# A change to a kernel

A Trainium2 kernel in Tile for eight cores. Each change is traced through the code before it is run; then its result is given, and at the end why.

## The inputs

From the reference program:

~~~python
D_MODEL = 1024
BATCH = 1
SEQ = 512
DEPTH = 2
HEAD_DIM = 64
ROPE_THETA = 10000.0
GRID_W = 64
EPS = 1e-6
NEG_INF = -1e30
A_HEADS = 8
A_KV_HEADS = 2
A_BLOCK = 128
LRU_WIDTH = 512
LRU_BLOCKS = 8
LRU_BLOCK_W = LRU_WIDTH // LRU_BLOCKS
LRU_C = 8.0
CONV_W = 4
CONV_LEFT = 2
C_HEADS = 8
C_KV_HEADS = 2
C_HALF_WINDOW = 128
C_BLOCK = 128
D_PATTERNS = ((128, 1), (512, 4), (2048, 16))
D_GROUPS = 3
D_HEADS = 4
D_BLOCK = 64
N_BRANCH = 4
MLP_HIDDEN = 4 * D_MODEL
IN_SIZES = (
    A_HEADS * HEAD_DIM, A_KV_HEADS * HEAD_DIM, A_KV_HEADS * HEAD_DIM,
    LRU_WIDTH, LRU_WIDTH,
    C_HEADS * HEAD_DIM, C_KV_HEADS * HEAD_DIM, C_KV_HEADS * HEAD_DIM,
    D_GROUPS * D_HEADS * HEAD_DIM, D_GROUPS * D_HEADS * HEAD_DIM, D_GROUPS * D_HEADS * HEAD_DIM,
    N_BRANCH * D_MODEL,
)
N_IN = sum(IN_SIZES)
kernel_name = "hybrid_parallel_gated_encoder"
_drawn_inputs = setup_float32
def setup_float32(seed: int = 0) -> dict:
    key = jax.random.key(0)
    ks = jax.random.split(key, 20)
    f32 = jnp.float32
    def nrm(k, shape, scale):
        return jax.random.normal(k, shape, f32) * scale
    a0 = jax.random.uniform(ks[9], (DEPTH, 2, LRU_WIDTH), f32, 0.9, 0.999)
    p = a0 ** (1.0 / LRU_C)
    lru_lambda = jnp.log(p) - jnp.log1p(-p)
    return {
        "x": nrm(ks[0], (BATCH, SEQ, D_MODEL), 1.0),
        "norm_mix_g": 1.0 + nrm(ks[1], (DEPTH, D_MODEL), 0.02),
        "w_in": nrm(ks[2], (DEPTH, D_MODEL, N_IN), D_MODEL ** -0.5),
        "gate_bias": nrm(ks[3], (DEPTH, N_BRANCH, D_MODEL), 0.02),
        "qk_norm_g": 1.0 + nrm(ks[4], (DEPTH, 2, HEAD_DIM), 0.02),
        "conv_w": nrm(ks[5], (DEPTH, CONV_W, LRU_WIDTH), CONV_W ** -0.5),
        "conv_b": nrm(ks[6], (DEPTH, LRU_WIDTH), 0.02),
        "lru_gate_w": nrm(ks[7], (DEPTH, 2, 2, LRU_BLOCKS, LRU_BLOCK_W, LRU_BLOCK_W), LRU_BLOCK_W ** -0.5),
        "lru_gate_b": nrm(ks[8], (DEPTH, 2, 2, LRU_WIDTH), 0.02),
        "lru_lambda": lru_lambda,
        "sink_logit": nrm(ks[10], (DEPTH, C_HEADS), 1.0),
        "w_proj_a": nrm(ks[11], (DEPTH, A_HEADS * HEAD_DIM, D_MODEL), (A_HEADS * HEAD_DIM) ** -0.5),
        "w_proj_b": nrm(ks[12], (DEPTH, LRU_WIDTH, D_MODEL), LRU_WIDTH ** -0.5),
        "w_proj_c": nrm(ks[13], (DEPTH, C_HEADS * HEAD_DIM, D_MODEL), (C_HEADS * HEAD_DIM) ** -0.5),
        "w_proj_d": nrm(ks[14], (DEPTH, D_HEADS * HEAD_DIM, D_MODEL), (D_HEADS * HEAD_DIM) ** -0.5),
        "w_out": nrm(ks[15], (DEPTH, D_MODEL, D_MODEL), D_MODEL ** -0.5),
        "norm_mlp_g": 1.0 + nrm(ks[16], (DEPTH, D_MODEL), 0.02),
        "w_mlp1": nrm(ks[17], (DEPTH, D_MODEL, MLP_HIDDEN), D_MODEL ** -0.5),
        "w_mlp2": nrm(ks[18], (DEPTH, MLP_HIDDEN, D_MODEL), MLP_HIDDEN ** -0.5),
        "norm_final_g": 1.0 + nrm(ks[19], (D_MODEL,), 0.02),
    }
def setup_float32(seed=0):
    import zlib
    import numpy as np
    out = dict(_drawn_inputs(seed))
    spreads = {}
    factors = {'gate_bias': 8.0,
     'qk_norm_g': 8.0,
     'lru_gate_b': 8.0,
     'sink_logit': 8.0,
     'norm_final_g': 2.871}
    for name, (base, spread) in spreads.items():
        noise = np.random.default_rng([zlib.crc32(name.encode()), seed]).standard_normal(out[name].shape)
        drawn = base * np.exp(spread * noise) if base else spread * noise
        out[name] = __import__('jax').numpy.asarray(drawn.astype(out[name].dtype))
    for name, factor in factors.items():
        out[name] = (out[name] * factor).astype(out[name].dtype)
    return out
def setup_inputs():
    return {k: jnp.asarray(v).astype(jnp.bfloat16) for k, v in setup_float32(0).items()}
~~~

## The kernel

This version passes the check below. Parts that the changes do not touch are left out, as marked.

~~~python
import numpy as np
import ml_dtypes
import concourse.bass as bass
from concourse import mybir
BF = mybir.dt.bfloat16
F32 = mybir.dt.float32
ALU = mybir.AluOpType
AF = mybir.ActivationFunctionType
AX = mybir.AxisListType
GROUPS = [list(range(8))]
CORES = ("core_a", "core_b", "hbm")
NEG = -1e30
EPS = 1e-6
I0 = (0, 16, 48, 64)
VEC = dict(gbias=0, qkg=8, convw=10, convb=18, lgb=20, lam=24)
NVEC = 26
def input_shard_spec():
    return {
        "x": (None, CORES, None),
        "gate_bias": (None, None, CORES),
        "conv_w": (None, None, CORES),
        "conv_b": (None, CORES),
# ... lines 23 to 33 left out
def _rope(pos, dim):
    inv = 10000.0 ** (-np.arange(0, dim, 2, dtype=np.float64) / dim)
    ang = pos.astype(np.float64)[:, None] * inv[None, :]
    return np.cos(ang).T, np.sin(ang).T
# ... lines 38 to 40 left out
    cc, cs = _rope(t % 64, 32)
    sc, ss = _rope(t, 64)
# ... lines 43 to 46 left out
    def qk(c, s):
        return np.stack([np.concatenate([c * 0.125, c], 0), np.concatenate([s * 0.125, s], 0)], 1)
# ... lines 49 to 58 left out
        pc, ps = s_c[:, tt], s_s[:, tt]
# ... lines 60 to 62 left out
    def rot(kind):
        m = np.zeros((64, 64))
        if kind == "a":
            pairs = [(o + u, o + 16 + u) for o in (0, 32) for u in range(16)]
        else:
            pairs = [(u, 32 + u) for u in range(32)]
        for x1, x2 in pairs:
            m[x2, x1] = -1.0
            m[x1, x2] = 1.0
        return m
# ... lines 73 to 79 left out
    def neg(valid):
        return np.where(valid, 0.0, NEG)
# ... lines 82 to 94 left out
def kernel(tc, ins, outs):
# ... lines 96 to 98 left out
    V, S, G, T = nc.vector, nc.scalar, nc.gpsimd, nc.tensor
# ... lines 100 to 103 left out
    cpool = tc.tile_pool(name="const", bufs=1)
    wpool = tc.tile_pool(name="weights", bufs=1)
    apool = tc.tile_pool(name="acts", bufs=1)
    pmm = tc.tile_pool(name="pmm", bufs=4, space=bass.MemoryType.PSUM)
    pbig = tc.tile_pool(name="pbig", bufs=2, space=bass.MemoryType.PSUM)
    E = mybir.EngineType
    order = tc.manual_schedule(engines={E.SP, E.Activation, E.PE, E.DVE})
    ppar = T.partition_id() % 2
    with cpool as cp, wpool as wp, apool as ap, pmm as pm, pbig as pb, order:
        def ct(shape, dt, name):
            return cp.tile(list(shape), dt, name=name)
        def mm(shape=(128, 512), dt=F32, name="mm"):
            return pm.tile(list(shape), dt, name=name, tag="mm")
        def big():
            return pb.tile([128, 2, 512], F32, name="sbig", tag="sbig")
        def at(shape, dt, name, tag=None, bufs=None):
            return ap.tile(list(shape), dt, name=name, tag=tag or name, **({"bufs": bufs} if bufs else {}))
        def dep(later, first):
            tc.add_manual_dep(later.ins, first.ins.name, mybir.DependencyInfo(
                mybir.DependencyClass.Sync, mybir.DependencyReason.DATA), reason="pace loads")
# ... lines 124 to 128 left out
        S.dma_start(out=mats[:], in_=tabs["mats"][:, :, :])
# ... lines 130 to 132 left out
        ident, _, blk, _, _, r_s = (mats[:, j, :] for j in range(6))
        W = []
        w_in = ins["w_in"]
        for l in range(2):
            W.append({
                "in": wp.tile([128, 8, 1600], BF, name=f"win{l}"),
                "ab": wp.tile([128, 8, 128], BF, name=f"wab{l}"),
                "cd": wp.tile([128, 8, 128], BF, name=f"wcd{l}"),
            })
        hd, kv, dh, gd = pid * 64, (pid // 4) * 64, (pid // 2) * 64, pid * 128
        GATE = [(1088 + 128 * b, 128, 4864 + 1024 * b, gd) for b in range(4)]
        WIN = [
# ... lines 145 to 154 left out
        def queue_in(l, a=0, b=None):
            wv = w_in[l].rearrange("(k p) c -> p k c", p=128)
            for dst, n, base, step in WIN[a:b]:
                pend.append((W[l]["in"][:, :, dst:dst + n], wv[:, :, bass.ds(step + base, n)]))
        def queue_proj(l):
            for key, lo, nm in (("ab", 0, "w_proj_a"), ("ab", 64, "w_proj_b"), ("cd", 0, "w_proj_c")):
                pend.append((W[l][key][lo:lo + 64, :, :], ins[nm][l].rearrange("(r p) c -> p r c", p=64)))
            pend.append((W[l]["cd"][64:128, 0:4, :], ins["w_proj_d"][l].rearrange("(r p) c -> p r c", p=64)))
        def queue_rest(l):
            wo = wp.tile([128, 8, 1024], BF, name="wo", tag="wo")
            w1 = wp.tile([128, 8, 512], BF, name="w1", tag="w1")
            w2 = wp.tile([128, 4, 1024], BF, name="w2", tag="w2")
            for t, nm, step in ((wo, "w_out", 2), (w1, "w_mlp1", 4), (w2, "w_mlp2", 2)):
                src = ins[nm][l].rearrange("(k p) c -> p k c", p=128)
                for k in range(0, t.shape[1], step):
                    pend.append((t[:, k:k + step, :], src[:, k:k + step, :]))
            W[l].update(wo=wo, w1=w1, w2=w2)
        def load(n, after=None):
            for j in range(min(n, len(pend))):
                dst, src = pend.pop(0)
                d = nc.sync.dma_start(out=dst, in_=src)
                if after is not None and j == 0:
                    dep(d, after)
# ... lines 178 to 191 left out
        def vload(key, off, n, src, lo=0, hi=128):
            r0 = VEC[key] + off
            pend.append((vraw[r0:r0 + n, lo:hi], src))
        def vecs(key, n):
            return vec[:, VEC[key]:VEC[key] + n]
# ... lines 197 to 208 left out
        gw = ct([128, 2, 2, 128], BF, "gw")
        G.memset(gw[:], 0.0)
        tab_a = ct([128, 2, 512], F32, "tab_a")
        tab_c = ct([128, 2, 512], BF, "tab_c")
        tk0 = ct([128, 2, 4, 64], BF, "tk0")
        par = pid % 2
        td = ct([128, 4, 256], BF, "td")
# ... lines 216 to 239 left out
        def col(val, name):
            t = ct([128, 1], F32, name)
            V.memset(t[:], val)
            return t
        tiny = col(1e-30, "tiny")
        lnhalf = col(float(np.log(0.5)), "lnhalf")
        qz = [ct([128, 256], BF, f"qz{g}") for g in range(2)]
# ... lines 247 to 251 left out
        sink = ct([128, 2], F32, "sink")
        lgbh = ct([128, 4], F32, "lgbh")
        gbh = ct([128, 8], F32, "gbh")
        sp4 = ct([128, 2], F32, "sp4")
        sp4n = ct([128, 2], F32, "sp4n")
        sp8n = ct([128, 2], F32, "sp8n")
        dg = ct([128, 2, 2, 128], BF, "dg")
        convw, convb, qkg = vecs("convw", 8), vecs("convb", 2), vecs("qkg", 2)
# ... lines 260 to 284 left out
        def exchange(dst_all, parts):
            with tc.collective(replica_groups=GROUPS, shared_outs=dst_all, sems=len(parts)) as cc:
                incs = []
                for j, (dst, src, kw) in enumerate(parts):
                    incs.append(cc.remote_dma_broadcast_einops(dst, src, remote_sem=cc.sems[j], **kw))
                for j, (dst, src, kw) in enumerate(parts):
                    cc.wait_inc(cc.sems[j], incs[j], acquire=[dst])
        def warm(n):
            ps = mm(name="warm")
            for _ in range(n):
                T.matmul(ps[:], ident, mats[:, 0:4, :], start=True, stop=True)
        REP = dict(repeat="R p f -> S p R f")
        REPK = dict(repeat="R p k t -> S p k R t")
        HALF = (slice(0, 256), slice(256, 512))
        KO = [(c, i, 4 * (i // 2) + 2 * c + i % 2) for c in range(2) for i in range(4)]
        def sumsq(x, parts):
            ssq = at([128, 2], F32, "ssq")
            for c, sl in enumerate(parts):
                junk = at([128, 512], BF, "junk", tag="sq")
                S.activation(junk[:, sl], x[:, sl], AF.Square, accum_out=ssq[:, c:c + 1])
            ps = mm((128, 1), F32, "ps_ssq")
            for c in range(len(parts)):
                T.matmul(ps[:], pair[:], ssq[:, c:c + 1], start=(c == 0), stop=(c == len(parts) - 1))
            return ps
        def rstd_of(x, parts=HALF):
            ps = sumsq(x, parts)
            ms = at([128, 1], F32, "ms")
            V.tensor_scalar(ms[:], ps[:], EPS, None, op0=ALU.add)
            r = at([128, 1], F32, "rstd")
            G.tensor_tensor(r[:], ms[:], mhalf[:], op=ALU.pow)
            return r
        mhalf = col(-0.5, "mhalf")
        def hq(t, c):
            return t[:, 2 * c:2 * c + 2, :].rearrange("p q (h t) -> p h q t", h=2)
        def chunk_t(x, c, j, l, dt, idm):
            pt = mm((128, 2, 128), dt, "pt")
            for q in range(2):
                T.transpose(pt[:, q, :], x[:, 256 * c + 128 * q:256 * c + 128 * q + 128], idm)
            src = pt[:].rearrange("p q (h t) -> p h q t", h=2)
            g = gains[:, j, l, :, 2 * c:2 * c + 2].unsqueeze(3).broadcast_to([128, 2, 2, 64])
            return src, g
        def v4(t):
            return t.rearrange("p (h q) t -> p h q t", h=2)
# ... lines 328 to 384 left out
        ACT_ONLY = {mybir.EngineType.Activation}
        L, R = slice(0, 64), slice(64, 128)
        def layer(l, x):
# ... lines 388 to 396 left out
            warm(3)
            def pace(n, ins_):
                load(n, ins_)
            def proj(c0, n, name, src=None):
                ps = mm((n, 512), F32, name)
                for c, i, k in KO:
                    T.matmul(ps[:], win[:, k, c0:c0 + n], hn[c][:, i, :], start=(c == 0 and i == 0), stop=(c == 1 and i == 3))
                return ps
            def proj_par(c0, n, name):
                ps = mm((n, 256), F32, name)
                for c, i, k in KO:
                    mv = hn[c][:, i, :].rearrange("p (i b q) -> p q b i", b=2, q=2)[:, bass.ds(ppar, 1)].rearrange("p q b i -> p (q b) i")
                    T.matmul(ps[:], win[:, k, c0:c0 + n], mv, start=(c == 0 and i == 0), stop=(c == 1 and i == 3))
                return ps
            def accum(ps, c0, src, cs, first, last, n=128):
                for c in cs:
                    for i in range(4):
                        k = 4 * (i // 2) + 2 * c + i % 2
                        T.matmul(ps[:], win[:, k, c0:c0 + n], src[c][:, i, :], start=(first and c == 0 and i == 0), stop=(last and c == 1 and i == 3))
            psa = mm(name="qka")
            accum(psa, 0, hn, (0, 1), True, False)
            for c in range(2):
                V.tensor_tensor(hn[c], hn[c], rbc.unsqueeze(1).broadcast_to([128, 4, 512]), op=ALU.mult)
            bxy, qkc = mm(name="bxy"), mm(name="qkc")
            accum(bxy, 256, hn, (0,), True, False)
            accum(qkc, 128, hn, (0,), True, False)
            accum(bxy, 256, hn, (1,), False, True)
            accum(qkc, 128, hn, (1,), False, True)
            V.tensor_copy(xpad[L, 2:514], bxy[L, :])
            S.activation(xpad[R, 0:512], bxy[L, :], AF.Copy)
            yv = at([128, 512], BF, "yv")
            V.tensor_copy(yv[R, :], bxy[R, :])
            y2 = at([128, 512], BF, "y2")
            gy = y2
            G.tensor_tensor(y2[R], yv[R], yv[R], op=ALU.mult)
            G.tensor_scalar(y2[R], y2[R], 0.044715, 1.0, op0=ALU.mult, op1=ALU.add)
            G.tensor_tensor(y2[R], y2[R], yv[R], op=ALU.mult)
            def rope(ps, cs, sn, outs_):
                n, f = ps.shape[0], ps.shape[1]
                t = at([n, f], BF, "re", bufs=3)
                S.activation(t[:], ps[:], AF.Copy)
                a1 = at([n, f], BF, "rope1", bufs=2)
                G.tensor_tensor(a1[:], t[:], cs, op=ALU.mult)
                def turn():
                    pr = mm((n, f), F32, "rot")
                    T.matmul(pr[:], r_s[0:n, 0:n], t[:], start=True, stop=True)
                    def fin():
                        a2_ = at([n, f], BF, "rope2")
                        V.tensor_tensor(a2_[:], pr[:], sn, op=ALU.mult)
                        res = []
                        for nm, sl in outs_:
                            if isinstance(nm, str):
                                o = at([sl.stop - sl.start, f], BF, nm)[:]
                            else:
                                o = nm[sl, :]
                            V.tensor_tensor(o, a1[sl, :], a2_[sl, :], op=ALU.add)
                            res.append(o)
                        return res
                    return fin
                return turn
            accum(psa, 0, hl, (0,), False, False)
            psc = mm(name="conv")
            for t in range(2):
                T.matmul(psc[:], dg[:, l, t, :], xpad[:, t:t + 512], start=(t == 0), stop=(t == 1))
            turn = rope(qkc, tab_c[:, 0, :], tab_c[:, 1, :], [("qc", L), ("kc", R)])
            xc = at([128, 512], BF, "xc")
            S.activation(xc[L, :], psc[L, :], AF.Identity, bias=convb[L, l:l + 1])
            V.tensor_scalar(xc[R, ::-1], psc[R, :], convb[R, l:l + 1], None, op0=ALU.add)
            accum(psa, 0, hl, (1,), False, True)
            psg = []
            for g in range(2):
                ps = mm(name="lg")
                T.matmul(ps[:], gw[:, l, g], xc[:], start=True, stop=True)
                psg.append(ps)
            def tanh_g(g):
                tg = at([128, 512], F32, f"tg{g}")
                S.activation(tg[:], psg[g][:], AF.Tanh, scale=0.5, bias=lgbh[:, 2 * l + g:2 * l + g + 1])
                return tg
            sq = at([128, 512], BF, "sq")
            S.activation(sq[:], psa[:], AF.Square)
            th0 = tanh_g(0)
            fin = turn()
            qc, kc = fin()
            ty = at([128, 512], F32, "lru_t")
            S.activation(ty[:], th0[:], AF.Tanh, scale=sp4[:, l:l + 1], bias=sp4[:, l:l + 1])
            a2 = at([128, 512], F32, "lru_a2")
            S.activation(a2[:], th0[:], AF.Exp, scale=sp8n[:, l:l + 1], bias=sp8n[:, l:l + 1])
            V.scalar_tensor_tensor(a2[:], a2[:], 1.0, ty[:], op0=ALU.add, op1=ALU.mult)
            qs = at([128, 512], F32, "qs")
            S.activation(qs[:], psa[:], AF.Copy, scale=qkg[:, l:l + 1])
            th1 = tanh_g(1)
            t1 = at([128, 512], F32, "t1")
            G.tensor_tensor(t1[:], qs[:], tab_a[:, 0, :], op=ALU.mult)
            vs = at([128, 4, 4, 64], BF, "vs")
            kt = vs[:, :, 3, :]
            vps = []
            def values(n2):
                ps = mm((128, 2, 256), F32, "vps")
                for u_ in range(2):
                    n = 2 * n2 + u_
                    for c, i, k in KO:
                        T.matmul(ps[:, u_, :], hn[c][:, i, 128 * n:128 * n + 128], win[:, k, 384:640], start=(c == 0 and i == 0), stop=(c == 1 and i == 3))
                vps.append(ps)
            def values_out(n2):
                return S.activation(vs[:, 2 * n2:2 * n2 + 2].rearrange("p n b e -> p n (b e)"), vps[n2][:], AF.Copy)
            q12p = proj_par(704, 128, "q12ps")
            k12p = proj_par(832, 128, "k12ps")
            pss = mm(name="pss")
            T.matmul(pss[:], ident, rb[:, 1, :], start=True, stop=False)
            T.matmul(pss[:], blk, sq[:], start=False, stop=True)
            prt = mm(name="rota")
            T.matmul(prt[:], ra[:], qs[:], start=True, stop=True)
            S.activation(a2[:], a2[:], AF.Ln, bias=tiny[:])
            rs = at([128, 512], F32, "rs")
            S.activation(rs[:], pss[:], AF.Ln, scale=1.0 / 64)
            pace(1, S.activation(rs[:], rs[:], AF.Exp, scale=-0.5))
            q0p = proj_par(640, 64, "q0ps")
            B_ = slice(0, 128)
            turn0 = rope(q0p, td[L, 0, :], td[L, 1, :], [("q0", L)])
            turn1 = rope(q12p, td[:, 0, :], td[:, 1, :], [(qz[0], L), (qz[1], R)])
            turn2 = rope(k12p, td[:, 2, :], td[:, 3, :], [("k12", B_)])
            V.tensor_tensor(qs[:], prt[:], tab_a[:, 1, :], op=ALU.mult)
            V.tensor_tensor(t1[:], t1[:], qs[:], op=ALU.add)
            gt = at([128, 4, 512], BF, "gt")
            gps = {}
            def gate(b):
                gps[b] = proj(1088 + 128 * b, 128, "gps")
            def gate_out(b):
                return S.activation(gt[:, b, :], gps[b][:], AF.Tanh, scale=0.5, bias=gbh[:, 4 * l + b:4 * l + b + 1])
            if l == 0:
                V.tensor_copy(sink[:], sinkr[:])
            def recip_diag(ls, n, name):
                ri = at([128, n], F32, name + "r")
                V.reciprocal(ri[:], ls[:])
                d = at([128, n, 128], BF, name)
                for j in range(n):
                    V.tensor_scalar(d[:, j, :], ident, ri[:, j:j + 1], None, op0=ALU.mult)
                return d
            def kbs_of(n):
                return [kb for kb in (n - 1, n, n + 1) if 0 <= kb < 4]
            mcx = at([128, 4], F32, "mcx")
            nmc = at([128, 4], F32, "nmc")
            pc = at([128, 4, 384], BF, "pc")
            lc = at([128, 4], F32, "lc")
            sc = []
            for n2 in range(2):
                sp = big()
                sc.append(sp)
                for u_ in range(2):
                    n = 2 * n2 + u_
                    kbs = kbs_of(n)
                    w_ = 128 * len(kbs)
                    T.matmul(sp[:, u_, 0:w_], qc[:, 128 * n:128 * n + 128], kc[:, 128 * kbs[0]:128 * kbs[0] + w_], start=True, stop=False)
                    edge = [kb for kb in kbs if kb != n]
                    for kb in edge:
                        mo = 128 * (kb - n) + 256
                        o = 128 * (kb - kbs[0])
                        T.matmul(sp[:, u_, o:o + 128], ident, mskc[:, mo:mo + 128], start=False, stop=(kb == edge[-1]))
            for n in range(4):
                w_ = 128 * len(kbs_of(n))
                V.tensor_reduce(mcx[:, n:n + 1], sc[n // 2][:, n % 2, 0:w_], axis=AX.X, op=ALU.max)
            V.tensor_scalar(nmc[:], mcx[:], sink[:, l:l + 1], -1.0, op0=ALU.max, op1=ALU.mult)
            V.tensor_tensor(t1[:], t1[:], rs[:], op=ALU.mult)
            values(0)
            fins = [t() for t in (turn0, turn1, turn2)]
            values(1)
            es = at([128, 4], F32, "es")
            S.activation(es[:], nmc[:], AF.Exp, bias=sink[:, l:l + 1])
            qa = at([128, 512], BF, "qa")
            ka = at([128, 512], BF, "ka")
            kl = at([64, 512], BF, "kl")
            S.activation(ka[R], t1[R], AF.Copy)
            S.activation(qa[L], t1[L], AF.Copy)
            G.tensor_copy(ka[L], ka[R])
            V.tensor_tensor(kl[:], t1[R], ka[R], op=ALU.subtract)
            V.tensor_tensor(qa[R], t1[L], qa[L], op=ALU.subtract)
            def exp_c(n):
                w_ = 128 * len(kbs_of(n))
                return S.activation(pc[:, n, 0:w_], sc[n // 2][:, n % 2, 0:w_], AF.Exp, bias=nmc[:, n:n + 1], accum_out=lc[:, n:n + 1])
            exp_c(0)
            pace(2, exp_c(1))
            exp_c(2)
            pace(1, exp_c(3))
            values_out(0)
            pace(2, values_out(1))
            (q0,), _, (k12,) = (f() for f in fins)
            V.tensor_tensor(lc[:], lc[:], es[:], op=ALU.add)
            dc = recip_diag(lc, 4, "dc")
            ka1 = at([128, 4, 64], BF, "ka1")
            G.tensor_tensor(ka1[:], kt, tk0[:, 0], op=ALU.mult)
            ka2 = at([128, 4, 64], BF, "ka2", tag="rope2")
            V.tensor_tensor(ka2[:].rearrange("p n (h e) -> p n h e", h=2), kt.rearrange("p n (h e) -> p n h e", h=2)[:, :, ::-1, :],
                            tk0[:, 1].rearrange("p n (h e) -> p n h e", h=2), op=ALU.mult)
            V.tensor_tensor(ka1[:], ka1[:], ka2[:], op=ALU.add)
            a = at([128, 512], F32, "lru_a")
            S.activation(a[:], th0[:], AF.Exp, scale=sp4n[:, l:l + 1], bias=sp4n[:, l:l + 1])
            sr = at([128, 512], BF, "sr", tag="lru_t")
            S.activation(sr[:], a2[:], AF.Exp, scale=0.5, bias=lnhalf[:])
            xs = at([128, 512], BF, "xs")
            G.tensor_tensor(xs[:], xc[:], sr[:], op=ALU.mult)
            S.activation(y2[R], y2[R], AF.Tanh, scale=0.7978845608028654)
            ma = at([128, 4], F32, "ma")
            nma = at([128, 4], F32, "nma")
            pa = at([128, 4, 512], BF, "pa")
            la = at([128, 4], F32, "la")
            sa = []
            for n2 in range(2):
                sp = big()
                sa.append(sp)
                h2_ = slice(2 * n2, 2 * n2 + 2)
                for u_ in range(2):
                    ns = slice(256 * n2 + 128 * u_, 256 * n2 + 128 * u_ + 128)
                    T.matmul(sp[:, u_, :], qa[:, ns], ka[:], start=True, stop=False)
                    T.matmul(sp[:, u_, :], qa[L, ns], kl[:], start=False, stop=True)
                V.tensor_reduce(ma[:, h2_], sp[:], axis=AX.X, op=ALU.max)
                V.tensor_scalar(nma[:, h2_], ma[:, h2_], -1.0, None, op0=ALU.mult)
            def exp_a(n):
                return S.activation(pa[:, n, :], sa[n // 2][:, n % 2, :], AF.Exp, bias=nma[:, n:n + 1], accum_out=la[:, n:n + 1])
            exp_a(0)
            pace(2, exp_a(1))
            vtp = proj_par(960, 128, "vtps")
            vt = at([128, 256], BF, "vt")
            pct = at([128, 4, 3, 128], BF, "pct")
            def turn_c(n):
                m = len(kbs_of(n))
                pt = mm((128, 3, 128), F32, "ptp")
                for j in range(m):
                    T.matmul(pt[:, j, :], pc[:, n, 128 * j:128 * j + 128], dc[:, n, :], start=True, stop=True)
                if n % 2:
                    V.tensor_copy(pct[:, n, 0:m], pt[:, 0:m])
                else:
                    S.activation(pct[:, n, 0:m], pt[:, 0:m], AF.Copy)
            def val_c(n):
                kbs = kbs_of(n)
                for j, kb in enumerate(kbs):
                    T.matmul(poc[:, 128 * n:128 * n + 128], vs[:, kb, 1, :], pct[:, n, j, :], start=(j == 0), stop=(j == len(kbs) - 1))
            pkt = mm((64, 4, 128), BF, "pkt")
            for n in range(4):
                T.transpose(pkt[:, n, :], ka1[:, n, :], ident)
            k0 = at([64, 512], BF, "k0")
            V.tensor_copy(k0[:], pkt[:].rearrange("p n t -> p (n t)"))
            turn_c(0)
            turn_c(1)
            exp_a(2)
            pace(2, exp_a(3))
            V.tensor_copy(vt[:], vtp[:])
            turn_c(2)
            turn_c(3)
            da = recip_diag(la, 4, "da")
            poc = mm((64, 512), F32, "poc")
            for n in range(4):
                val_c(n)
            md = at([128, 2], F32, "md")
            md2 = at([128, 2], F32, "md2")
            nmd = at([128, 2], F32, "nmd")
            s0 = big()
            s1 = mm((128, 2, 256), F32, "s1")
            T.matmul(s1[:], ident, msk12[:].rearrange("p (g b) i -> p g (b i)", g=2), start=True, stop=False)
            for g in range(2):
                for b in range(2):
                    bs = slice(128 * b, 128 * b + 128)
                    T.matmul(s1[:, g, bs], qz[g][:, bs], k12[:, bs], start=False, stop=(g == 1 and b == 1))
                T.matmul(s0[:, g, :], ident, msk0[:, g, :], start=True, stop=False)
            for b in range(2):
                T.matmul(s0[:, b, :], q0[:, 128 * b:128 * b + 128], k0[:], start=False, stop=True)
            V.tensor_reduce(md2[:], s1[:].rearrange("p g (b i) -> p b g i", b=2), axis=AX.XY, op=ALU.max)
            V.tensor_reduce(md[:], s0[:], axis=AX.X, op=ALU.max)
            V.tensor_tensor(md[:], md[:], md2[:], op=ALU.max)
            V.tensor_scalar(nmd[:], md[:], -1.0, None, op0=ALU.mult)
            ld = at([128, 2], F32, "ld")
            ld2 = at([128, 2], F32, "ld2")
            p0 = at([128, 2, 512], BF, "p0", tag="tg0")
            p12 = at([128, 2, 2, 128], BF, "p12")
            def exp_d(b):
                S.activation(p12[:, b], s1[:, :, 128 * b:128 * b + 128], AF.Exp, bias=nmd[:, b:b + 1], accum_out=ld2[:, b:b + 1])
                return S.activation(p0[:, b, :], s0[:, b, :], AF.Exp, bias=nmd[:, b:b + 1], accum_out=ld[:, b:b + 1])
            pat = at([128, 4, 4, 128], BF, "pat")
            def turn_a(n, e):
                pt = mm((128, 4, 128), F32, "ptp")
                for kb in range(4):
                    T.matmul(pt[:, kb, :], pa[:, n, 128 * kb:128 * kb + 128], da[:, n, :], start=True, stop=True)
                if e:
                    V.tensor_copy(pat[:, n], pt[:])
                else:
                    S.activation(pat[:, n], pt[:], AF.Copy)
            turn_a(0, 0)
            yc = at([64, 512], BF, "yc")
            S.activation(yc[:], poc[:], AF.Copy)
            turn_a(1, 0)
            gate(0)
            exp_d(0)
            exp_d(1)
            u = th1
            V.scalar_tensor_tensor(u[:], th1[:], 1.0, xs[:], op0=ALU.add, op1=ALU.mult)
            turn_a(2, 1)
            turn_a(3, 1)
            h = at([128, 512], BF, "lru_h", tag="xc")
            V.tensor_tensor(ld[:], ld[:], ld2[:], op=ALU.add)
            dd = recip_diag(ld, 2, "dd")
            V.tensor_tensor_scan(h[:], a[:], u[:], 0.0, op0=ALU.mult, op1=ALU.add)
            gate(1)
            pace(2, gate_out(0))
            v12 = at([128, 2, 128], BF, "v12")
            ps = mm((128, 2, 128), BF, "v12ps")
            for b in range(2):
                T.transpose(ps[:, b, :], vt[:, 128 * b:128 * b + 128], ident)
            pt0 = mm((128, 4, 2, 64), F32, "ptp")
            pt1 = mm((128, 2, 2, 128), F32, "ptp")
            for b in range(2):
                for kb in range(4):
                    T.matmul(pt0[:, kb, b, :], p0[:, b, 128 * kb:128 * kb + 128], dd[:, b, I0[kb]:I0[kb] + 64], start=True, stop=True)
                for g in range(2):
                    T.matmul(pt1[:, b, g, :], p12[:, b, g, :], dd[:, b, :], start=True, stop=True)
            pace(2, gate_out(1))
            pd0 = at([128, 4, 2, 64], BF, "pd0")
            S.activation(pd0[:], pt0[:], AF.Copy)
            V.tensor_copy(v12[:], ps[:])
            pd1 = at([128, 2, 2, 128], BF, "pd1")
            V.tensor_copy(pd1[:], pt1[:])
            poa = mm((64, 512), F32, "poa")
            for kb in range(4):
                T.matmul(poa[:], vs[:, kb, 0, :], pat[:, :, kb, :], start=(kb == 0), stop=(kb == 3))
            psh = mm(name="hsum")
            T.matmul(psh[R, :], mats[:, 0, 0:64], h[:], start=True, stop=False)
            T.matmul(psh[R, :], mats[:, 0, 64:128], h[:, ::-1], start=False, stop=True)
            V.scalar_tensor_tensor(gy[R], y2[R], 1.0, yv[R], op0=ALU.add, op1=ALU.mult)
            yb = at([128, 512], BF, "yb", tag="sq")
            V.scalar_tensor_tensor(yb[R, :], psh[R, :], 0.5, gy[R, :], op0=ALU.mult, op1=ALU.mult)
            ya = at([64, 512], BF, "ya")
            S.activation(ya[:], poa[:], AF.Copy)
            pod = mm((128, 2, 128), F32, "pod")
            for b in range(2):
                for g in range(2):
                    T.matmul(pod[R, b, :], v12[:, b, 64 * g:64 * g + 64], pd1[:, b, g, :], start=(g == 0), stop=False)
                for kb in range(4):
                    T.matmul(pod[R, b, I0[kb]:I0[kb] + 64], vs[:, kb, 2, :], pd0[:, kb, b, :], start=False, stop=(kb == 3))
            yd = at([128, 256], BF, "yd", tag="vt")
            V.tensor_copy(yd[R, :], pod[R].rearrange("p b i -> p (b i)"))
            gate(2)
            pace(2, gate_out(2))
            yab = at([128, 8, 512], BF, "yab", tag="b1")
            ycd = at([128, 8, 512], BF, "ycd", tag="b2")
            exchange([yab[:], ycd[:]], [
                (ycd[L], yc[:], REP),
                (yab[R], yb[R, :], REP),
                (yab[L], ya[:], REP),
                (ycd[R, :, 0:256], yd[R, :], REP),
            ])
            gate(3)
            gate_out(3)
            mt = at([128, 4, 512], BF, "mt", tag="pa")
            def merge(pairs, pre=None):
                ps = {b: mm(name="pj") for b in pairs}
                for r in range(8):
                    for b in pairs:
                        wt, yt = (wab, yab) if b < 2 else (wcd, ycd)
                        s = (L, R, L, R)[b]
                        if b < 3:
# ... lines 755 to 836 left out
        fin = at([128, 2, 256], BF, "fin", tag="mg")
# ... lines 838 to 849 left out
~~~

## The check

Each version is built for the chip and then run in the instruction-level simulator with its race detector on. The run must end, and the outputs must be finite and agree with the reference within bounds. A version can fail by a data race, a semaphore race, a deadlock, NaN or inf, wrong values, a read of memory that it has not written, or a refusal by the build. The simulator fills memory that was never written with NaN and refuses most reads of bytes that still belong to an earlier tile. Tile gives a tile its slot at its first write; tiles of one tag take their slots in the order in which the code first writes them, while other ready work may be reordered; a deadlock over slots is found when the kernel is built.

## Change 1, to the kernel above

~~~diff
--- before.py
+++ after.py
@@ -428,13 +428,14 @@
             V.tensor_copy(yv[R, :], bxy[R, :])
             y2 = at([128, 512], BF, "y2")
             gy = y2
-            G.tensor_tensor(y2[R], yv[R], yv[R], op=ALU.mult)
-            G.tensor_scalar(y2[R], y2[R], 0.044715, 1.0, op0=ALU.mult, op1=ALU.add)
-            G.tensor_tensor(y2[R], y2[R], yv[R], op=ALU.mult)
-            def rope(ps, cs, sn, outs_):
+            accum(psa, 0, hl, (0, 1), False, True)
+            def rope(ps, cs, sn, outs_, on_act=False):
                 n, f = ps.shape[0], ps.shape[1]
                 t = at([n, f], BF, "re", bufs=3)
-                S.activation(t[:], ps[:], AF.Copy)
+                if on_act:
+                    S.activation(t[:], ps[:], AF.Copy)
+                else:
+                    V.tensor_copy(t[:], ps[:])
                 a1 = at([n, f], BF, "rope1", bufs=2)
                 G.tensor_tensor(a1[:], t[:], cs, op=ALU.mult)
                 def turn():
@@ -454,75 +455,33 @@
                         return res
                     return fin
                 return turn
-            accum(psa, 0, hl, (0,), False, False)
             psc = mm(name="conv")
             for t in range(2):
                 T.matmul(psc[:], dg[:, l, t, :], xpad[:, t:t + 512], start=(t == 0), stop=(t == 1))
-            turn = rope(qkc, tab_c[:, 0, :], tab_c[:, 1, :], [("qc", L), ("kc", R)])
-            xc = at([128, 512], BF, "xc")
-            S.activation(xc[L, :], psc[L, :], AF.Identity, bias=convb[L, l:l + 1])
-            V.tensor_scalar(xc[R, ::-1], psc[R, :], convb[R, l:l + 1], None, op0=ALU.add)
-            accum(psa, 0, hl, (1,), False, True)
-            psg = []
-            for g in range(2):
-                ps = mm(name="lg")
-                T.matmul(ps[:], gw[:, l, g], xc[:], start=True, stop=True)
-                psg.append(ps)
-            def tanh_g(g):
-                tg = at([128, 512], F32, f"tg{g}")
-                S.activation(tg[:], psg[g][:], AF.Tanh, scale=0.5, bias=lgbh[:, 2 * l + g:2 * l + g + 1])
-                return tg
+            turn = rope(qkc, tab_c[:, 0, :], tab_c[:, 1, :], [("qc", L), ("kc", R)], True)
+            fin = turn()
             sq = at([128, 512], BF, "sq")
             S.activation(sq[:], psa[:], AF.Square)
-            th0 = tanh_g(0)
-            fin = turn()
-            qc, kc = fin()
-            ty = at([128, 512], F32, "lru_t")
-            S.activation(ty[:], th0[:], AF.Tanh, scale=sp4[:, l:l + 1], bias=sp4[:, l:l + 1])
-            a2 = at([128, 512], F32, "lru_a2")
-            S.activation(a2[:], th0[:], AF.Exp, scale=sp8n[:, l:l + 1], bias=sp8n[:, l:l + 1])
-            V.scalar_tensor_tensor(a2[:], a2[:], 1.0, ty[:], op0=ALU.add, op1=ALU.mult)
             qs = at([128, 512], F32, "qs")
             S.activation(qs[:], psa[:], AF.Copy, scale=qkg[:, l:l + 1])
-            th1 = tanh_g(1)
             t1 = at([128, 512], F32, "t1")
             G.tensor_tensor(t1[:], qs[:], tab_a[:, 0, :], op=ALU.mult)
-            vs = at([128, 4, 4, 64], BF, "vs")
-            kt = vs[:, :, 3, :]
-            vps = []
-            def values(n2):
-                ps = mm((128, 2, 256), F32, "vps")
-                for u_ in range(2):
-                    n = 2 * n2 + u_
-                    for c, i, k in KO:
-                        T.matmul(ps[:, u_, :], hn[c][:, i, 128 * n:128 * n + 128], win[:, k, 384:640], start=(c == 0 and i == 0), stop=(c == 1 and i == 3))
-                vps.append(ps)
-            def values_out(n2):
-                return S.activation(vs[:, 2 * n2:2 * n2 + 2].rearrange("p n b e -> p n (b e)"), vps[n2][:], AF.Copy)
-            q12p = proj_par(704, 128, "q12ps")
-            k12p = proj_par(832, 128, "k12ps")
+            xc = at([128, 512], BF, "xc")
+            V.tensor_scalar(xc[L, :], psc[L, :], convb[L, l:l + 1], None, op0=ALU.add)
+            V.tensor_scalar(xc[R, ::-1], psc[R, :], convb[R, l:l + 1], None, op0=ALU.add)
+            qc, kc = fin()
             pss = mm(name="pss")
             T.matmul(pss[:], ident, rb[:, 1, :], start=True, stop=False)
             T.matmul(pss[:], blk, sq[:], start=False, stop=True)
             prt = mm(name="rota")
             T.matmul(prt[:], ra[:], qs[:], start=True, stop=True)
-            S.activation(a2[:], a2[:], AF.Ln, bias=tiny[:])
             rs = at([128, 512], F32, "rs")
             S.activation(rs[:], pss[:], AF.Ln, scale=1.0 / 64)
             pace(1, S.activation(rs[:], rs[:], AF.Exp, scale=-0.5))
-            q0p = proj_par(640, 64, "q0ps")
-            B_ = slice(0, 128)
-            turn0 = rope(q0p, td[L, 0, :], td[L, 1, :], [("q0", L)])
-            turn1 = rope(q12p, td[:, 0, :], td[:, 1, :], [(qz[0], L), (qz[1], R)])
-            turn2 = rope(k12p, td[:, 2, :], td[:, 3, :], [("k12", B_)])
             V.tensor_tensor(qs[:], prt[:], tab_a[:, 1, :], op=ALU.mult)
             V.tensor_tensor(t1[:], t1[:], qs[:], op=ALU.add)
-            gt = at([128, 4, 512], BF, "gt")
-            gps = {}
-            def gate(b):
-                gps[b] = proj(1088 + 128 * b, 128, "gps")
-            def gate_out(b):
-                return S.activation(gt[:, b, :], gps[b][:], AF.Tanh, scale=0.5, bias=gbh[:, 4 * l + b:4 * l + b + 1])
+            q12p = proj_par(704, 128, "q12ps")
+            B_ = slice(0, 128)
             if l == 0:
                 V.tensor_copy(sink[:], sinkr[:])
             def recip_diag(ls, n, name):
@@ -552,53 +511,71 @@
                         mo = 128 * (kb - n) + 256
                         o = 128 * (kb - kbs[0])
                         T.matmul(sp[:, u_, o:o + 128], ident, mskc[:, mo:mo + 128], start=False, stop=(kb == edge[-1]))
-            for n in range(4):
+            def max_c(n):
                 w_ = 128 * len(kbs_of(n))
                 V.tensor_reduce(mcx[:, n:n + 1], sc[n // 2][:, n % 2, 0:w_], axis=AX.X, op=ALU.max)
-            V.tensor_scalar(nmc[:], mcx[:], sink[:, l:l + 1], -1.0, op0=ALU.max, op1=ALU.mult)
+            def exp_c(n):
+                w_ = 128 * len(kbs_of(n))
+                return S.activation(pc[:, n, 0:w_], sc[n // 2][:, n % 2, 0:w_], AF.Exp, bias=nmc[:, n:n + 1], accum_out=lc[:, n:n + 1])
             V.tensor_tensor(t1[:], t1[:], rs[:], op=ALU.mult)
-            values(0)
-            fins = [t() for t in (turn0, turn1, turn2)]
-            values(1)
-            es = at([128, 4], F32, "es")
-            S.activation(es[:], nmc[:], AF.Exp, bias=sink[:, l:l + 1])
             qa = at([128, 512], BF, "qa")
             ka = at([128, 512], BF, "ka")
             kl = at([64, 512], BF, "kl")
             S.activation(ka[R], t1[R], AF.Copy)
             S.activation(qa[L], t1[L], AF.Copy)
+            turn1 = rope(q12p, td[:, 0, :], td[:, 1, :], [(qz[0], L), (qz[1], R)])
+            max_c(0)
+            max_c(1)
             G.tensor_copy(ka[L], ka[R])
             V.tensor_tensor(kl[:], t1[R], ka[R], op=ALU.subtract)
+            max_c(2)
+            max_c(3)
+            V.tensor_scalar(nmc[:], mcx[:], sink[:, l:l + 1], -1.0, op0=ALU.max, op1=ALU.mult)
             V.tensor_tensor(qa[R], t1[L], qa[L], op=ALU.subtract)
-            def exp_c(n):
-                w_ = 128 * len(kbs_of(n))
-                return S.activation(pc[:, n, 0:w_], sc[n // 2][:, n % 2, 0:w_], AF.Exp, bias=nmc[:, n:n + 1], accum_out=lc[:, n:n + 1])
+            k12p = proj_par(832, 128, "k12ps")
+            q0p = proj_par(640, 64, "q0ps")
+            turn2 = rope(k12p, td[:, 2, :], td[:, 3, :], [("k12", B_)])
+            turn0 = rope(q0p, td[L, 0, :], td[L, 1, :], [("q0", L)])
+            psg = []
+            for g in range(2):
+                ps = mm(name="lg")
+                T.matmul(ps[:], gw[:, l, g], xc[:], start=True, stop=True)
+                psg.append(ps)
+            def tanh_g(g):
+                tg = at([128, 512], F32, f"tg{g}")
+                S.activation(tg[:], psg[g][:], AF.Tanh, scale=0.5, bias=lgbh[:, 2 * l + g:2 * l + g + 1])
+                return tg
+            es = at([128, 4], F32, "es")
+            S.activation(es[:], nmc[:], AF.Exp, bias=sink[:, l:l + 1])
             exp_c(0)
-            pace(2, exp_c(1))
+            exp_c(1)
+            th0 = tanh_g(0)
             exp_c(2)
-            pace(1, exp_c(3))
-            values_out(0)
-            pace(2, values_out(1))
-            (q0,), _, (k12,) = (f() for f in fins)
-            V.tensor_tensor(lc[:], lc[:], es[:], op=ALU.add)
-            dc = recip_diag(lc, 4, "dc")
-            ka1 = at([128, 4, 64], BF, "ka1")
-            G.tensor_tensor(ka1[:], kt, tk0[:, 0], op=ALU.mult)
-            ka2 = at([128, 4, 64], BF, "ka2", tag="rope2")
-            V.tensor_tensor(ka2[:].rearrange("p n (h e) -> p n h e", h=2), kt.rearrange("p n (h e) -> p n h e", h=2)[:, :, ::-1, :],
-                            tk0[:, 1].rearrange("p n (h e) -> p n h e", h=2), op=ALU.mult)
-            V.tensor_tensor(ka1[:], ka1[:], ka2[:], op=ALU.add)
-            a = at([128, 512], F32, "lru_a")
-            S.activation(a[:], th0[:], AF.Exp, scale=sp4n[:, l:l + 1], bias=sp4n[:, l:l + 1])
-            sr = at([128, 512], BF, "sr", tag="lru_t")
-            S.activation(sr[:], a2[:], AF.Exp, scale=0.5, bias=lnhalf[:])
-            xs = at([128, 512], BF, "xs")
-            G.tensor_tensor(xs[:], xc[:], sr[:], op=ALU.mult)
-            S.activation(y2[R], y2[R], AF.Tanh, scale=0.7978845608028654)
+            pace(2, exp_c(3))
+            th1 = tanh_g(1)
+            fins = [turn1()]
+            vs = at([128, 4, 4, 64], BF, "vs")
+            kt = vs[:, :, 3, :]
+            vps = []
+            def values(n2):
+                ps = mm((128, 2, 256), F32, "vps")
+                for u_ in range(2):
+                    n = 2 * n2 + u_
+                    for c, i, k in KO:
+                        T.matmul(ps[:, u_, :], hn[c][:, i, 128 * n:128 * n + 128], win[:, k, 384:640], start=(c == 0 and i == 0), stop=(c == 1 and i == 3))
+                vps.append(ps)
+            def values_out(n2):
+                return S.activation(vs[:, 2 * n2:2 * n2 + 2].rearrange("p n b e -> p n (b e)"), vps[n2][:], AF.Copy)
+            values(0)
+            pace(1, values_out(0))
+            fins += [turn2(), turn0()]
             ma = at([128, 4], F32, "ma")
             nma = at([128, 4], F32, "nma")
             pa = at([128, 4, 512], BF, "pa")
             la = at([128, 4], F32, "la")
+            _, (k12,), (q0,) = (f() for f in fins)
+            V.tensor_tensor(lc[:], lc[:], es[:], op=ALU.add)
+            dc = recip_diag(lc, 4, "dc")
             sa = []
             for n2 in range(2):
                 sp = big()
@@ -612,40 +589,51 @@
                 V.tensor_scalar(nma[:, h2_], ma[:, h2_], -1.0, None, op0=ALU.mult)
             def exp_a(n):
                 return S.activation(pa[:, n, :], sa[n // 2][:, n % 2, :], AF.Exp, bias=nma[:, n:n + 1], accum_out=la[:, n:n + 1])
+            ty = at([128, 512], F32, "lru_t")
+            S.activation(ty[:], th0[:], AF.Tanh, scale=sp4[:, l:l + 1], bias=sp4[:, l:l + 1])
+            values(1)
             exp_a(0)
-            pace(2, exp_a(1))
-            vtp = proj_par(960, 128, "vtps")
-            vt = at([128, 256], BF, "vt")
+            exp_a(1)
+            pace(2, values_out(1))
+            exp_a(2)
+            pace(1, exp_a(3))
+            a2 = at([128, 512], F32, "lru_a2")
+            S.activation(a2[:], th0[:], AF.Exp, scale=sp8n[:, l:l + 1], bias=sp8n[:, l:l + 1])
+            ka1 = at([128, 4, 64], BF, "ka1")
+            G.tensor_tensor(ka1[:], kt, tk0[:, 0], op=ALU.mult)
+            ka2 = at([128, 4, 64], BF, "ka2", tag="rope2")
+            V.tensor_tensor(ka2[:].rearrange("p n (h e) -> p n h e", h=2), kt.rearrange("p n (h e) -> p n h e", h=2)[:, :, ::-1, :],
+                            tk0[:, 1].rearrange("p n (h e) -> p n h e", h=2), op=ALU.mult)
+            V.tensor_tensor(ka1[:], ka1[:], ka2[:], op=ALU.add)
+            v12p = mm((128, 2, 128), F32, "v12ps")
+            for b in range(2):
+                for c, i, k in KO:
+                    st = hn[c][:, i, :].rearrange("p (i b q) -> p b q i", b=2, q=2)[:, b, bass.ds(ppar, 1)].rearrange("p q i -> p (q i)")
+                    T.matmul(v12p[:, b, :], st, win[:, k, 960:1088], start=(c == 0 and i == 0), stop=(c == 1 and i == 3))
+            v12 = at([128, 2, 128], BF, "v12")
             pct = at([128, 4, 3, 128], BF, "pct")
             def turn_c(n):
                 m = len(kbs_of(n))
                 pt = mm((128, 3, 128), F32, "ptp")
                 for j in range(m):
                     T.matmul(pt[:, j, :], pc[:, n, 128 * j:128 * j + 128], dc[:, n, :], start=True, stop=True)
-                if n % 2:
-                    V.tensor_copy(pct[:, n, 0:m], pt[:, 0:m])
-                else:
-                    S.activation(pct[:, n, 0:m], pt[:, 0:m], AF.Copy)
+                V.tensor_copy(pct[:, n, 0:m], pt[:, 0:m])
             def val_c(n):
                 kbs = kbs_of(n)
                 for j, kb in enumerate(kbs):
                     T.matmul(poc[:, 128 * n:128 * n + 128], vs[:, kb, 1, :], pct[:, n, j, :], start=(j == 0), stop=(j == len(kbs) - 1))
+            turn_c(0)
+            turn_c(1)
             pkt = mm((64, 4, 128), BF, "pkt")
             for n in range(4):
                 T.transpose(pkt[:, n, :], ka1[:, n, :], ident)
             k0 = at([64, 512], BF, "k0")
             V.tensor_copy(k0[:], pkt[:].rearrange("p n t -> p (n t)"))
-            turn_c(0)
-            turn_c(1)
-            exp_a(2)
-            pace(2, exp_a(3))
-            V.tensor_copy(vt[:], vtp[:])
+            V.tensor_copy(v12[:], v12p[:])
+            da = recip_diag(la, 4, "da")
+            V.scalar_tensor_tensor(a2[:], a2[:], 1.0, ty[:], op0=ALU.add, op1=ALU.mult)
             turn_c(2)
             turn_c(3)
-            da = recip_diag(la, 4, "da")
-            poc = mm((64, 512), F32, "poc")
-            for n in range(4):
-                val_c(n)
             md = at([128, 2], F32, "md")
             md2 = at([128, 2], F32, "md2")
             nmd = at([128, 2], F32, "nmd")
@@ -663,6 +651,19 @@
             V.tensor_reduce(md[:], s0[:], axis=AX.X, op=ALU.max)
             V.tensor_tensor(md[:], md[:], md2[:], op=ALU.max)
             V.tensor_scalar(nmd[:], md[:], -1.0, None, op0=ALU.mult)
+            poc = mm((64, 512), F32, "poc")
+            for n in range(4):
+                val_c(n)
+            S.activation(a2[:], a2[:], AF.Ln, bias=tiny[:])
+            a = at([128, 512], F32, "lru_a")
+            S.activation(a[:], th0[:], AF.Exp, scale=sp4n[:, l:l + 1], bias=sp4n[:, l:l + 1])
+            sr = at([128, 512], BF, "sr", tag="lru_t")
+            S.activation(sr[:], a2[:], AF.Exp, scale=0.5, bias=lnhalf[:])
+            G.tensor_tensor(y2[R], yv[R], yv[R], op=ALU.mult)
+            G.tensor_scalar(y2[R], y2[R], 0.044715, 1.0, op0=ALU.mult, op1=ALU.add)
+            G.tensor_tensor(y2[R], y2[R], yv[R], op=ALU.mult)
+            xs = at([128, 512], BF, "xs")
+            G.tensor_tensor(xs[:], xc[:], sr[:], op=ALU.mult)
             ld = at([128, 2], F32, "ld")
             ld2 = at([128, 2], F32, "ld2")
             p0 = at([128, 2, 512], BF, "p0", tag="tg0")
@@ -670,7 +671,15 @@
             def exp_d(b):
                 S.activation(p12[:, b], s1[:, :, 128 * b:128 * b + 128], AF.Exp, bias=nmd[:, b:b + 1], accum_out=ld2[:, b:b + 1])
                 return S.activation(p0[:, b, :], s0[:, b, :], AF.Exp, bias=nmd[:, b:b + 1], accum_out=ld[:, b:b + 1])
+            exp_d(0)
+            exp_d(1)
             pat = at([128, 4, 4, 128], BF, "pat")
+            gt = at([128, 4, 512], BF, "gt")
+            gps = {}
+            def gate(b):
+                gps[b] = proj(1088 + 128 * b, 128, "gps")
+            def gate_out(b):
+                return S.activation(gt[:, b, :], gps[b][:], AF.Tanh, scale=0.5, bias=gbh[:, 4 * l + b:4 * l + b + 1])
             def turn_a(n, e):
                 pt = mm((128, 4, 128), F32, "ptp")
                 for kb in range(4):
@@ -679,27 +688,24 @@
                     V.tensor_copy(pat[:, n], pt[:])
                 else:
                     S.activation(pat[:, n], pt[:], AF.Copy)
-            turn_a(0, 0)
             yc = at([64, 512], BF, "yc")
+            turn_a(0, 1)
+            turn_a(1, 1)
             S.activation(yc[:], poc[:], AF.Copy)
-            turn_a(1, 0)
             gate(0)
-            exp_d(0)
-            exp_d(1)
+            pace(2, gate_out(0))
             u = th1
             V.scalar_tensor_tensor(u[:], th1[:], 1.0, xs[:], op0=ALU.add, op1=ALU.mult)
-            turn_a(2, 1)
-            turn_a(3, 1)
+            turn_a(2, 0)
+            turn_a(3, 0)
             h = at([128, 512], BF, "lru_h", tag="xc")
             V.tensor_tensor(ld[:], ld[:], ld2[:], op=ALU.add)
             dd = recip_diag(ld, 2, "dd")
             V.tensor_tensor_scan(h[:], a[:], u[:], 0.0, op0=ALU.mult, op1=ALU.add)
-            gate(1)
-            pace(2, gate_out(0))
-            v12 = at([128, 2, 128], BF, "v12")
-            ps = mm((128, 2, 128), BF, "v12ps")
-            for b in range(2):
-                T.transpose(ps[:, b, :], vt[:, 128 * b:128 * b + 128], ident)
+            S.activation(y2[R], y2[R], AF.Tanh, scale=0.7978845608028654)
+            poa = mm((64, 512), F32, "poa")
+            for kb in range(4):
+                T.matmul(poa[:], vs[:, kb, 0, :], pat[:, :, kb, :], start=(kb == 0), stop=(kb == 3))
             pt0 = mm((128, 4, 2, 64), F32, "ptp")
             pt1 = mm((128, 2, 2, 128), F32, "ptp")
             for b in range(2):
@@ -707,31 +713,28 @@
                     T.matmul(pt0[:, kb, b, :], p0[:, b, 128 * kb:128 * kb + 128], dd[:, b, I0[kb]:I0[kb] + 64], start=True, stop=True)
                 for g in range(2):
                     T.matmul(pt1[:, b, g, :], p12[:, b, g, :], dd[:, b, :], start=True, stop=True)
-            pace(2, gate_out(1))
             pd0 = at([128, 4, 2, 64], BF, "pd0")
             S.activation(pd0[:], pt0[:], AF.Copy)
-            V.tensor_copy(v12[:], ps[:])
             pd1 = at([128, 2, 2, 128], BF, "pd1")
             V.tensor_copy(pd1[:], pt1[:])
-            poa = mm((64, 512), F32, "poa")
-            for kb in range(4):
-                T.matmul(poa[:], vs[:, kb, 0, :], pat[:, :, kb, :], start=(kb == 0), stop=(kb == 3))
+            ya = at([64, 512], BF, "ya")
+            S.activation(ya[:], poa[:], AF.Copy)
             psh = mm(name="hsum")
             T.matmul(psh[R, :], mats[:, 0, 0:64], h[:], start=True, stop=False)
             T.matmul(psh[R, :], mats[:, 0, 64:128], h[:, ::-1], start=False, stop=True)
             V.scalar_tensor_tensor(gy[R], y2[R], 1.0, yv[R], op0=ALU.add, op1=ALU.mult)
             yb = at([128, 512], BF, "yb", tag="sq")
             V.scalar_tensor_tensor(yb[R, :], psh[R, :], 0.5, gy[R, :], op0=ALU.mult, op1=ALU.mult)
-            ya = at([64, 512], BF, "ya")
-            S.activation(ya[:], poa[:], AF.Copy)
+            gate(1)
             pod = mm((128, 2, 128), F32, "pod")
             for b in range(2):
                 for g in range(2):
                     T.matmul(pod[R, b, :], v12[:, b, 64 * g:64 * g + 64], pd1[:, b, g, :], start=(g == 0), stop=False)
                 for kb in range(4):
                     T.matmul(pod[R, b, I0[kb]:I0[kb] + 64], vs[:, kb, 2, :], pd0[:, kb, b, :], start=False, stop=(kb == 3))
-            yd = at([128, 256], BF, "yd", tag="vt")
+            yd = at([128, 256], BF, "yd")
             V.tensor_copy(yd[R, :], pod[R].rearrange("p b i -> p (b i)"))
+            pace(2, gate_out(1))
             gate(2)
             pace(2, gate_out(2))
             yab = at([128, 8, 512], BF, "yab", tag="b1")
~~~

### Trace

**Step 1. Hunks.**
- Hunk 1: the three GpSimd `y2` ops leave. `psa` takes both `hl` halves at once. `rope` copies on DVE unless `on_act`.
- Hunk 2: `xc[L]` goes from ACT to DVE. The gate (`lg`), `th0`/`th1`, `values` and the D projections move later.
- Hunk 3: `max_c(n)`, the DVE order of `kl`/`qa`, and the new place of `lg`, `turn1`, `turn2`, `turn0`, `values(0)`; `fins` is reordered.
- Hunk 4: `values(1)`, the `exp_a` order, `v12p` made directly in PSUM instead of `vt` plus transposes, `turn_c` all on DVE.
- - Hunk 5: `poc` after `s1`; the `a2` Ln, `a`, `sr`, `y2`, `xs` later.
- - Hunks 7 to 9: `exp_d` earlier, `gate_out(0)` earlier, `gate(1)` later, `turn_a` engines swapped, `poa` earlier, `yd` under its own tag.
- Paced loads change in number. PSUM tags: `mm` (4 banks), `sbig` (2 of two banks).

**Step 2. `psa` accumulation.** `accum(psa, 0, hn, (0, 1), True, False)` starts the group; `accum(psa, 0, hl, (0, 1), False, True)` now ends it: for c=0, i=0 start is False, for c=1, i=3 stop is True. The bank is `psa`'s alone, so `bxy` and `qkc` cannot clear its bits. The readers `sq` and `qs` come after. The writer of `hl` is left out, but the loop names the same bytes as the two old calls.

**Step 3. Could four `mm` banks deadlock, PE, ACT and DVE being in written order?** Strictest reading: tile n needs tile n-4 released.
- 1 psa, 2 bxy, 3 qkc, 4 psc. 5 rot needs psa: ACT's Square and `qs` copy precede every reader of rot.
- 6 pss needs bxy: the two `xpad` copies and `yv`. 7 prt needs qkc: the ACT rope copy. 8 q12p needs psc: both `xc` writes, on DVE before `fin()`.
- 9 k12p needs rot 5: `fin`'s multiply. 10 q0p needs pss: ACT Ln. 11 lg0 needs prt: DVE `qs`. 12 lg1 needs q12p: DVE `turn1` copy.
- - 13 rot(turn1) needs k12p, 14 vps0 needs q0p: two DVE copies after `nmc`, which needs `sc`, already issued on PE.
- 15 rot(turn2) needs lg0: `th0`, after `exp_c(1)`. 16 rot(turn0) needs lg1: `th1`, after `exp_c(3)`. Neither exponential needs a later PE instruction.

No cycle so far.

**Step 4. The middle tiles.** 17 vps1 needs rot 13: DVE's fin of `turn1`. DVE's earlier work waits on nothing later on PE. 18 v12p needs vps0: `values_out(0)`. 19 and 20 (`turn_c`) need rots 15 and 16: DVE fins. 21 pkt needs vps1: `values_out(1)`, after `exp_a(1)`, whose `nma` comes from DVE reductions written before `ka2`.

DVE's `ka2` waits for `values_out(1)`; that waits for PE's `values(1)` and `exp_a(0..1)`, all met by earlier instructions. 22 turn_c(2) needs v12p: `V.tensor_copy(v12[:], v12p[:])`, written before `da`. 23 needs 19, 24 s1 needs 20, 25 poc needs pkt via `k0`. These close.

**Step 5. The last tiles.** 26 and 27 turn_a(0), (1) need 22 and 23: DVE copies. 28 gps0 needs s1: `md2` and both `exp_d`, now ahead of `yc` on ACT. 29 turn_a(2) needs poc: `yc`. 30 needs 26; 31 poa needs 27, both on DVE. 32 pt0 needs gps0: `gate_out(0)`, ahead of `turn_a(2)` on ACT. 33 pt1 needs 29, 34 psh needs 30: ACT copies. 35 gate(1) needs poa: `ya`. 36 pod needs pt0: `pd0`. 37 gate(2) needs pt1: `pd1`. 38 gate(3) needs psh: `yb`. Each release stands behind instructions that do not need the waiting tile.

**Step 6. `sbig`.** `sc[0]`, `sc[1]`, `sa[0]`, `sa[1]`, `s0`. `sa[0]` waits for `max_c(0..1)` and `exp_c(0..1)`; `sa[1]` for those of 2 and 3; `s0` for `exp_a(0..1)`. All are written earlier, and PE's `values(1)`, which ACT needs later, precedes `s0`.

**Step 7. Rope buffers.** `re` has 3: the fourth writer, `turn0`, needs the `qkc` copy freed by its GpSimd multiply and PE turn, both early. `rope1` has 2: `turn0`'s `a1` waits for `turn1`'s fin on DVE. That fin needs rot 13 and `turn1`'s `a1`, the second in the tag. DVE runs the fins as turn1, turn2, turn0, so no reverse edge appears. `rope2` has one slot, used by three fins and then `ka2`, all on DVE.

The unpacking `_, (k12,), (q0,)` matches `[turn1()]` then `[turn2(), turn0()]`: two results, one, one.

**Step 8. Is `v12p` the same values?** Token index is 4i+2b+q. The old `vt` column 128b+i held token 4i+2b+ppar, and the transpose gave row i. The new stationary `[:, b, bass.ds(ppar, 1)]` is [128, 128] at step 4 and yields row i of block b, times `win[:, k, 960:1088]`. Same matrix, without the bf16 rounding before a copy that only moved data. The two groups run one after the other, so the second start clears bits of a finished group; PSUM data stays, as the Trainium skill says of `first_mm`. 1 KiB fits one bank, output is fp32.

Is a register offset legal on a stationary operand? `ppar` is a PE value and served moving operands. The Trainium skill gives no rule on register offsets for the stationary side; its weight-load step range includes 4. This stays a residual risk of refusal.

**Step 9. Tag reuse and values in the LRU branch.** `ty` and `sr` share `lru_t`: `sr` follows DVE's `a2[:], a2[:], 1.0, ty[:]`. `p0` takes `tg0`: `th0`'s readers `ty`, `a2`, `a` all precede `exp_d(0)` on ACT. `h` takes `xc`: its readers are the `lg` matmuls and GpSimd's `xs`, and `u` needs `xs` before the scan. The `a2` chain is Exp, stt, Ln, Exp in order. `y2`'s three GpSimd ops precede the Tanh and the `gy` op; `yv[R]` is written at the top and never rewritten. `yb` on `sq` follows PE's read of `sq`.

**Step 10. Operands.** `V.tensor_scalar(xc[L, :], psc[L, :], ...)` has one PSUM input and a pointer scalar on the same partitions. The DVE copies of `q12p`, `k12p`, `q0p` and `pt` write SBUF. No GpSimd op reads PSUM. `exp_c` runs after all of `nmc`, and `lc` is added after all four. `poc` is bound before `val_c` is called. `yd` takes 512 bytes as `vt` did.

**Step 11. Do fewer paced loads leave a weight unloaded?** Printed count before, through `gate_out(2)`: 1+2+1+2+2+2+2+2+2 = 16. After: 1+2+1+2+1+2+2+2 = 13. `load` pops the queue, so three entries slip later. Each `queue_rest` adds 8 and `queue_proj` 4. Which entries are pending at a layer's start, and whether the left-out merge and MLP code drains the rest before use, is not shown. No printed read is proved to precede its load; the question stays open as the main doubt.

**Step 12. Forecast.** No cycle, race or wrong index follows from the printed lines. The riskiest new access is the strided, register-offset read of `hn` as stationary for `v12p`; its index arithmetic is closed by `[:, b, bass.ds(ppar, 1)]`, its legality only in part. Behind it stands the shortfall of three loads, which would show as unwritten weights. A pass is the likelier outcome.

Verdict before the run: it passes the check (chance of passing: 70 in 100).

### Result

The version passed the check.

## Why change 1 passed

A near version deadlocked:

~~~text
concourse.bass_interp.DeadlockException: Deadlock detected!
Tile ptp_724 (needed by I-729, InstMatmult from kernel.py::713) is waiting for a slot of tag 'mm' of pool 'pmm' (bufs=4); all of that tag's slots are held by gps_687, poa_718, ptp_723, v12ps_572.
If the tiles on a line above must be live at the same time, raise bufs= for their tag or give some of them another tag.
Core 0, ins I-730, InstMatmult from kernel.py::713 deadlocked waiting for instruction I-729, InstMatmult from kernel.py::713 to start in instruction I-730
Core 0, ins I-731, InstMatmult from kernel.py::711 deadlocked waiting for instruction I-730, InstMatmult from kernel.py::713 to start in instruction I-731
[cut]
~~~

From that version to this one:

~~~diff
--- before.py
+++ after.py
@@ -630,4 +630,5 @@
             k0 = at([64, 512], BF, "k0")
             V.tensor_copy(k0[:], pkt[:].rearrange("p n t -> p (n t)"))
+            V.tensor_copy(v12[:], v12p[:])
             da = recip_diag(la, 4, "da")
             V.scalar_tensor_tensor(a2[:], a2[:], 1.0, ty[:], op0=ALU.add, op1=ALU.mult)
@@ -693,4 +694,5 @@
             S.activation(yc[:], poc[:], AF.Copy)
             gate(0)
+            pace(2, gate_out(0))
             u = th1
             V.scalar_tensor_tensor(u[:], th1[:], 1.0, xs[:], op0=ALU.add, op1=ALU.mult)
@@ -716,5 +718,4 @@
             pd1 = at([128, 2, 2, 128], BF, "pd1")
             V.tensor_copy(pd1[:], pt1[:])
-            V.tensor_copy(v12[:], v12p[:])
             ya = at([64, 512], BF, "ya")
             S.activation(ya[:], poa[:], AF.Copy)
@@ -726,5 +727,4 @@
             V.scalar_tensor_tensor(yb[R, :], psh[R, :], 0.5, gy[R, :], op0=ALU.mult, op1=ALU.mult)
             gate(1)
-            pace(2, gate_out(0))
             pod = mm((128, 2, 128), F32, "pod")
             for b in range(2):
~~~

The weak place is the four slots of `mm` where `pt1` is first written. On PE one loop interleaves `pt0` and `pt1`, so `pt0` is complete only in its b=1 trip, after `pt1` already needs a slot in b=0.

In the near version the holders named are `gps_687`, `poa_718`, `ptp_723` and `v12ps_572`; `ptp_724` waits. It is `pt1`: the hunk header puts `pd1 = at(` at line 716 of the near version, so line 713 is the `pt1` matmul and line 711 the `pt0` matmul. `pd0` frees `pt0` but needs the b=1 matmuls. On ACT `ya`, which frees `poa`, and `pace(2, gate_out(0))`, which frees the gate bank, both stand behind `pd0`. On DVE `V.tensor_copy(v12[:], v12p[:])` stands behind `V.tensor_copy(pd1[:], pt1[:])`, which needs `pt1` itself. Every release waits for the allocation: a cycle found at build.

The passing version frees two of the four earlier. The `v12` copy stands before `da = recip_diag(la, 4, "da")`, and `pace(2, gate_out(0))` follows `gate(0)`, ahead of `turn_a(2, 0)` on ACT. Neither needs `pt1`. One of the two would likely give `pt1` its slot; that was not run. The deciding rule comes from the message and the slot rule in the check: first writes of one tag take slots in written order, and a slot returns only after its readers, which run in order on these engines.

On a chip. No chip run of this version is shown, and a pass in the simulator leaves that open.

The trace in hindsight. Steps 4 and 5 decided it: `v12p` released by "written before `da`", and "32 pt0 needs gps0: `gate_out(0)`, ahead of `turn_a(2)` on ACT", are the two releases that the near version writes only after `pd1` and `pd0`. The interleaving of `pt0` with `pt1` was not noted, though the count closes without it.

Step 1: "Hunks 7 to 9" is false; the diff has eight hunks. Step 7: "used by three fins and then `ka2`" is false; `rope2` serves four fins, that of `qkc` included.

Step 11 rested on left-out drain lines; its 16 and 13 recount correctly. The pass settles its open door and step 8's build doubt about the register-offset stationary for this checker. Step 2 also leaned on the unseen writer of `hl`.

To carry over. When PSUM readers are reordered under a shared tag, list the live tiles at each first write and check that all the releasing reads of one of them stand, each on its engine's queue, ahead of every instruction that needs the new tile, directly or through another engine. Check this especially where one loop interleaves writes to two tiles on an engine kept in written order, since the first is then not complete until the second has a slot.
